# A change to a kernel

A Trainium2 kernel in Tile. Each change is traced through the code before it is run; then its result is given, and at the end why.

## The inputs

From the reference program:

~~~python
D_MODEL = 2048
BATCH = 1
SEQ = 256
DEPTH = 2
N_MIXERS = 2
N_ATTN = (DEPTH + 1) // 2
N_HGRN = DEPTH // 2
ATTN_HEAD_DIM = 64
ATTN_HEADS = D_MODEL // ATTN_HEAD_DIM
ATTN_KV_HEADS = ATTN_HEADS // 8
ATTN_GROUP = ATTN_HEADS // ATTN_KV_HEADS
WINDOW = 128
BLOCK = 128
ATTN_Q_DIM = ATTN_HEADS * ATTN_HEAD_DIM
ATTN_KV_DIM = ATTN_KV_HEADS * ATTN_HEAD_DIM
ATTN_IN_DIM = ATTN_Q_DIM + 2 * ATTN_KV_DIM
ATTN_SCALE = 1.0 / math.sqrt(ATTN_HEAD_DIM)
HGRN_EXPAND = 128
HGRN_HEADS = D_MODEL // HGRN_EXPAND
HGRN_DK = HGRN_EXPAND
HGRN_DV = D_MODEL // HGRN_HEADS
HGRN_FDIM = HGRN_HEADS * HGRN_DK
HGRN_IDIM = HGRN_HEADS * HGRN_DV
HGRN_IN_DIM = 2 * HGRN_FDIM + 2 * HGRN_IDIM
HGRN_SCALE = 1.0 / math.sqrt(HGRN_DK)
CHUNK = 64
D_FF = 4 * D_MODEL
N_MOD = 6
EPS = 1e-6
kernel_name = "hybrid_swa_hgrn2_block"
_first_inputs = setup_inputs
_narrow_inputs = setup_inputs
~~~

The reference program's inputs, by name, type and shape:

~~~text
x: float32 [1, 256, 2048]
c: float32 [1, 2048]
mod_w: float32 [2, 2048, 12288]
mod_b: float32 [2, 12288]
norm_mix: float32 [2, 2048]
norm_mlp: float32 [2, 2048]
attn_w_in: float32 [1, 2048, 2560]
attn_w_out: float32 [1, 2048, 2048]
attn_q_gain: float32 [1, 64]
attn_k_gain: float32 [1, 64]
attn_sinks: float32 [1, 32]
hgrn_w_in: float32 [1, 2048, 8192]
hgrn_w_out: float32 [1, 2048, 2048]
hgrn_o_gain: float32 [1, 16, 128]
hgrn_lb_logits: float32 [2, 2048]
mlp_w1: float32 [2, 2048, 8192]
mlp_w2: float32 [2, 8192, 2048]
~~~

## The kernel

This version passes the check below. Parts that the changes do not touch are left out, as marked.

~~~python
from contextlib import ExitStack
import concourse.bass as bass
import concourse.tile as tile
from concourse import mybir
from concourse._compat import with_exitstack
F32 = mybir.dt.float32
F32R = mybir.dt.float32r
I32 = mybir.dt.int32
AF = mybir.ActivationFunctionType
ALU = mybir.AluOpType
AX = mybir.AxisListType
P = 128
T = 256
D = 2048
KB = 16
F = 8192
NCHUNK = F // D
EPS = 1e-6
HEADS = 32
HD = 64
NQ = 16
# ... lines 22 to 27 stand in the diff
NB = 4
NW = 5
@with_exitstack
def trunk(ctx, tc, a, out):
    nc = tc.nc
    pe, dve, act, sp, pool_q = nc.tensor, nc.vector, nc.scalar, nc.sync, nc.gpsimd
    const = ctx.enter_context(tc.tile_pool(name="const", bufs=1))
    wpool = ctx.enter_context(tc.tile_pool(name="wpool", bufs=NW))
# ... lines 36 to 76 stand in the diff
    dve.tensor_tensor(out=om, in0=l0, in1=l1, op=ALU.max)
    dve.tensor_tensor(out=l0, in0=l0, in1=om, op=ALU.subtract)
    dve.tensor_tensor(out=l1, in0=l1, in1=om, op=ALU.subtract)
    act.activation(out=lbl, in_=lbl, func=AF.Exp)
    dve.tensor_tensor(out=om, in0=l0, in1=l1, op=ALU.add)
# ... lines 82 to 84 left out
    dve.tensor_tensor(out=lb, in0=l0, in1=l1, op=ALU.add)
    dve.tensor_tensor(out=lb, in0=lb, in1=l0, op=ALU.subtract)
    dve.tensor_scalar(out=om, in0=lb, scalar1=-1.0, scalar2=1.0, op0=ALU.mult, op1=ALU.add)
    def rsqrt(v, y, t, b):
        dve.tensor_scalar(out=y.bitcast(I32), in0=v.bitcast(I32), scalar1=-0.5,
                          scalar2=float(0x5F3759DF), op0=ALU.mult, op1=ALU.add)
        dve.tensor_scalar(out=b, in0=v, scalar1=-0.5, scalar2=None, op0=ALU.mult)
        for _ in range(3):
            dve.tensor_tensor(out=t, in0=y, in1=y, op=ALU.mult)
            dve.tensor_tensor(out=t, in0=t, in1=b, op=ALU.mult)
            dve.scalar_tensor_tensor(out=y, in0=t, scalar=1.5, in1=y, op0=ALU.add, op1=ALU.mult)
    seq = []
    wpos = []
    def put(items, mod_items=(), per=None):
        mod_items = list(mod_items)
        n = len(items)
        done = 0
        for i, it in enumerate(items):
            want = -(-len(mod_items) * (i + 1) // n) if per is None else min(len(mod_items), per(i))
            while done < want:
                seq.append(mod_items[done])
                done += 1
            wpos.append(len(seq))
            seq.append(("w", len(wpos) - 1, it))
        seq.extend(mod_items[done:])
    def mods_of(l, which, k0=0, n=KB):
# ... lines 111 to 124 stand in the diff
        if c > 0:
            rest += [a["mlp1a"][(c - 1) * 16 + n] for n in range(16)]
        rest += [a["mlp2"][0, n * NCHUNK + c] for n in range(16)]
    put(rest, mods_of(0, G2) + two(1, SC1, SH1, 0, KB) + mods_of(1, G1))
    put([a["hin"][i] for i in range(64)], (two(1, SC2, SH2, 0, KB))[:26])
    put([a["hout"][n] for n in range(16)], (two(1, SC2, SH2, 0, KB))[26:], per=lambda i: i + 1)
    rest = []
    for c in range(NCHUNK):
        rest += [a["mlp1b"][c * 16 + n] for n in range(16)]
        rest += [a["mlp2"][1, n * NCHUNK + c] for n in range(16)]
    put(rest, mods_of(1, G2), per=lambda i: i // 4 + 1)
# ... lines 136 to 148 stand in the diff
        e = seq[p]
        r = raws.pop(p)
        if e[0] == "m":
# ... lines 152 to 157 stand in the diff
                part = r[:, i * (D // 2):(i + 1) * (D // 2)]
                wh = wpool.tile([P, D // 2], F32R, tag="wh", name="wh")
                wl = wpool.tile([P, D // 2], F32R, tag="wl", name="wl")
                act.copy(out=wh, in_=part)
# ... lines 162 to 172 stand in the diff
            prep_one()
    bg = []
    bgst = {"slot": 0, "n": 0}
    def later(delay, fn):
        bg.append((bgst["slot"] + delay, bgst["n"], fn))
        bgst["n"] += 1
        bg.sort(key=lambda e: (e[0], e[1]))
    def hook():
        bgst["slot"] += 1
        while bg and bg[0][0] <= bgst["slot"]:
            bg.pop(0)[2]()
    def flush():
        while bg:
            hook()
    def mmtile():
        return psum.tile([P, 2 * T], F32, tag="mm", name="mm", bufs=3)
    def wtile(key, kb):
        wh, wl = W[key][kb // KH]
        c = slice((kb % KH) * P, (kb % KH + 1) * P)
        return wh[:, c], wl[:, c]
    def mm_std(op, evac, count=1):
        keys = list(range(st["w"], st["w"] + count))
        ahead(count - 1)
        pss = [mmtile() for _ in keys]
        for kb in range(KB):
            while op[kb] is None:
                hook()
            for i, key in enumerate(keys):
# ... lines 201 to 204 left out
                if (kb * count + i) % 4 == 3:
                    hook()
        for i, key in enumerate(keys):
            evac(pss[i])
            W.pop(key)
        st["w"] += count
        ahead(LAG - 1)
    def three(ps, wh, wl, o, first, last):
        pe.matmul(ps, lhsT=wh, rhs=o[:, :T], start=first, stop=False)
        pe.matmul(ps, lhsT=wh, rhs=o[:, T:2 * T], start=False, stop=False)
        pe.matmul(ps, lhsT=wl, rhs=o[:, :T], start=False, stop=last)
    def mm_u(op, evac):
        key = st["w"]
        ahead(0)
        ps = mmtile()
        for kb in range(KB):
# ... lines 221 to 225 left out
            if kb % 4 == 3:
                hook()
        sc = tmp.tile([P, 1], F32, tag="swc", name="swc", bufs=4)
        dve.tensor_reduce(out=sc, in_=ps[:, T:T + 2], axis=AX.X, op=ALU.add)
        evac(ps[:, :T], sc)
        W.pop(key)
        st["w"] += 1
        ahead(LAG - 1)
    def mm_half(op, half, evac):
        key = st["w"]
        ahead(0)
        ps = mmtile()
        for u in range(2):
            wh, wl = W[key][u]
            for k in range(KH):
                three(ps[:, u * T:(u + 1) * T], wh[:, k * P:(k + 1) * P], wl[:, k * P:(k + 1) * P],
                      op[half * KH + k], k == 0, k == KH - 1)
                if k % 4 == 3:
                    hook()
        evac(ps)
        W.pop(key)
        st["w"] += 1
        ahead(LAG - 1)
    def mm_v(op, half, ps, first, last):
        key = st["w"]
        ahead(0)
        for k in range(KH):
            wh, wl = W[key][k // 4]
            c = slice((k % 4) * T, (k % 4 + 1) * T)
            o = op[half * KH + k]
            for b in range(2):
                f = first and k == 0 and b == 0
                hs = slice(b * P, (b + 1) * P)
                ls = slice(T + b * P, T + (b + 1) * P)
# ... lines 260 to 268 left out
    def wt(cols=T, name="w"):
        return tmp.tile([P, cols], F32, tag="w", name=name, bufs=3)
    def total(ps, out_t):
        t = wt()
        act.copy(out=t, in_=ps[:, T:])
        dve.tensor_tensor(out=out_t, in0=ps[:, :T], in1=t, op=ALU.add)
    def hilo(opt, src_t):
        act.copy(out=opt[:, :T], in_=src_t)
        dve.tensor_tensor(out=opt[:, T:2 * T], in0=src_t, in1=opt[:, :T].bitcast(F32), op=ALU.subtract)
    nstate = {}
    def norm_add(kb):
        sq = wt()
# ... lines 281 to 288 left out
    def norm_rstd():
        ss = psum.tile([P, 2], F32, tag="sm", name="sst", bufs=1)
        for b in range(2):
            pe.matmul(ss[:, b:b + 1], lhsT=nstate["sc"][:, b * P:(b + 1) * P], rhs=quad,
                      start=True, stop=True)
        sm = tmp.tile([P, 8], F32, tag="nsm", name="nsm")
        dve.tensor_scalar(out=sm[:, 0:2], in0=ss, scalar1=1.0 / D, scalar2=EPS,
                          op0=ALU.mult, op1=ALU.add)
        rsqrt(sm[:, 0:2], sm[:, 2:4], sm[:, 4:6], sm[:, 6:8])
        dg = tmp.tile([P, T], F32, tag="dg", name="dg", bufs=1)
        for b in range(2):
            dve.tensor_scalar(out=dg[:, b * P:(b + 1) * P], in0=ident, scalar1=sm[:, 2 + b:3 + b],
                              scalar2=None, op0=ALU.mult)
        nstate["dg"] = dg
    def norm_bcast():
        rb = psum.tile([P, T], F32, tag="sm", name="rb", bufs=1)
        pe.matmul(rb, lhsT=ones, rhs=nstate["dg"], start=True, stop=True)
        rbs = tmp.tile([P, T], F32, tag="rbs", name="rbs", bufs=1)
        act.copy(out=rbs, in_=rb)
        return rbs
# ... lines 309 to 311 left out
    gsc = const.tile([P, 4, KB], F32, tag="gsc", name="gsc")
    def mod_bias(l, which, k0=0, n=KB):
        s = mods[:, l, which * 16 + k0: which * 16 + k0 + n]
        dve.tensor_tensor(out=s, in0=s, in1=modb[:, l, which * 16 + k0: which * 16 + k0 + n],
                          op=ALU.add)
    def mod_prep(l, half, k0=0, n=KB):
        sh, sc = (SH1, SC1) if half == 0 else (SH2, SC2)
        mod_bias(l, sh, k0, n)
        mod_bias(l, sc, k0, n)
        g = l * 2 + half
        dve.scalar_tensor_tensor(out=gsc[:, g, k0:k0 + n],
                                 in0=mods[:, l, sc * 16 + k0: sc * 16 + k0 + n], scalar=1.0,
                                 in1=gains[:, g, k0:k0 + n], op0=ALU.add, op1=ALU.mult)
    def make_h(l, half, rbs, kb, s):
        sh = SH1 if half == 0 else SH2
        g = l * 2 + half
        t = tmp.tile([P, T], F32, tag="ht", name="ht", bufs=2)
        dve.scalar_tensor_tensor(out=t, in0=X[kb], scalar=gsc[:, g, kb:kb + 1], in1=rbs,
                                 op0=ALU.mult, op1=ALU.mult)
        shc = mods[:, l, sh * 16 + kb: sh * 16 + kb + 1]
        h = optile(sets[s], kb)
        act.activation(out=h[:, :T], in_=t, func=AF.Identity, bias=shc)
        dve.scalar_tensor_tensor(out=h[:, T:2 * T], in0=t, scalar=shc, in1=h[:, :T].bitcast(F32),
                                 op0=ALU.add, op1=ALU.subtract)
        return h
    sets = ["h", "o"]
    def optile(s, kb, dt=F32R):
        return xpool.tile([P, 2 * T + 2], dt, tag=f"{s}{kb}", name=f"{s}{kb}")
    def make_u(l, half, kb):
        g = gsc[:, l * 2 + half, kb:kb + 1]
        u = optile(sets[0], kb)
        act.activation(out=u[:, :T], in_=X[kb], func=AF.Copy, scale=g)
        act.copy(out=u[:, T:T + 2], in_=ustate["sw"][:, kb, :].bitcast(F32))
        dve.scalar_tensor_tensor(out=u[:, T + 2:], in0=X[kb], scalar=g, in1=u[:, :T].bitcast(F32),
                                 op0=ALU.mult, op1=ALU.subtract)
        return u
    def start_u(l, half):
        sh = SH1 if half == 0 else SH2
        c = mods[:, l, sh * 16: sh * 16 + KB]
        sw = tmp.tile([P, KB, 2], F32R, tag="sw", name="swt", bufs=1)
        act.copy(out=sw[:, :, 0], in_=c)
        dve.tensor_tensor(out=sw[:, :, 1], in0=c, in1=sw[:, :, 0].bitcast(F32), op=ALU.subtract)
        ustate["sw"] = sw
        ustate["next"] = (l, half)
        ustate["U"] = [None] * KB
    def resid(l, which, n, ps):
        y = wt()
        total(ps, y)
        dve.scalar_tensor_tensor(out=X[n], in0=y, scalar=mods[:, l, which * 16 + n: which * 16 + n + 1],
                                 in1=X[n], op0=ALU.mult, op1=ALU.add)
    def evac_res(l, which, n):
        def f(ps):
            resid(l, which, n, ps)
            finish_x(n)
        return f
    ustate = {"U": None, "next": None}
    def finish_x(n):
        if ustate["next"] is not None:
            ustate["U"][n] = make_u(*ustate["next"], n)
        if n < KB - 1:
            later(2, lambda: norm_add(n))
        elif ustate["next"] is None:
            norm_add(n)
# ... lines 375 to 383 stand in the diff
        dist = ap.tile([P, T], F32, tag="dist", name="dist", bufs=1)
        pool_q.dma_start(out=dist, in_=a["dist"])
        kz = [ap.tile([P, 2, T], F32, tag=f"kz{g}", name=f"kz{g}", bufs=1) for g in range(4)]
        for t in kz:
            dve.memset(t, 0.0)
        vnat = ap.tile([P, 2, T], F32, tag="vnat", name="vnat", bufs=1)
        kqs = ap.tile([P, 1], F32, tag="kqs", name="kqs", bufs=1)
        dve.scalar_tensor_tensor(out=kqs, in0=kq[:, 0:1], scalar=HD ** -0.5, in1=kq[:, 1:2],
                                 op0=ALU.mult, op1=ALU.mult)
        sl = [slice(hh * HD, (hh + 1) * HD) for hh in range(2)]
        cut = [slice(0, P), slice(P, 384)]
        qts = {}
        rq = {}
        def flat(t):
            return t.rearrange("p a b -> p (a b)")
        def head_rstd(sqs):
            ss = psum.tile([P, T], F32, tag="sm", name="ssq", bufs=1)
            for u, sq in enumerate(sqs):
                pe.matmul(ss[32 * u:32 * u + 32, :], lhsT=sel, rhs=sq, start=True, stop=True)
            n = 32 * len(sqs)
            sc = wt()
            act.copy(out=sc[:n], in_=ss[:n])
            box = {}
            def fin():
# ... lines 408 to 414 stand in the diff
                        out=v[:, 0, :m].rearrange("p (u b h) -> p u b h", b=2, h=2)[:, :, b, :],
                        in0=tp[:, b, :n].rearrange("p (u c) -> p u c", c=32)[:, :, :2],
                        scalar1=1.0 / HD, scalar2=EPS, op0=ALU.mult, op1=ALU.add)
                rsqrt(v[:, 0, :m], v[:, 1, :m], v[:, 2, :m], v[:, 3, :m])
                return v[:, 1, :]
            return fin
        def evac_k(ps, part):
            ks = ap.tile([P, 2 * T], F32, tag="qt", name="ks", bufs=3)
            dve.tensor_tensor(out=ks, in0=ps, in1=part, op=ALU.add)
            sq = wt(2 * T)
            act.activation(out=sq, in_=ks, func=AF.Square)
            def f1():
                fin = head_rstd([sq[:, u * T:(u + 1) * T] for u in range(2)])
                later(1, lambda: f2(fin))
            def f2(fin):
                r = fin()
                rx = wt(2 * T)
                dve.tensor_copy(out=rx.rearrange("p (c d) -> p c d", d=HD),
                                in_=r[:, :8].unsqueeze(2).to_broadcast([P, 8, HD]))
                later(1, lambda: f3(rx))
            def f3(rx):
                rb = psum.tile([P, 2 * T], F32, tag="sm", name="rbk", bufs=1)
                for i in range(4):
                    pe.matmul(rb[:, i * P:(i + 1) * P], lhsT=rx[:, i * P:(i + 1) * P], rhs=ident,
# ... lines 439 to 442 left out
                for g in range(4):
                    j, hh = divmod(g, 2)
                    act.copy(out=kz[g][sl[hh], hh, :], in_=kn[sl[hh], j, :])
                    pool_q.dma_start(out=kz[g][sl[1 - hh], 1 - hh, :], in_=kn[sl[hh], j, :])
            later(1, f1)
        def evac_q(i, ps, part):
            qt = ap.tile([P, 2 * T], F32, tag="qt", name="qt", bufs=3)
# ... lines 450 to 478 stand in the diff
            for hh in range(2):
                slope = 2.0 ** (-8.0 * (2 * n + hh + 1) / HEADS)
                bt = tmp.tile([P, T], F32, tag="dg", name="bias", bufs=1)
                act.activation(out=bt, in_=dist, func=AF.Copy, scale=slope)
# ... lines 483 to 489 stand in the diff
                                  in_=L[:, :, cut[b]], axis=AX.X, op=ALU.max)
            dve.tensor_tensor(out=m, in0=m, in1=sink2[:, 4 * n:4 * n + 4], op=ALU.max)
            dve.tensor_scalar(out=nm, in0=m, scalar1=-1.0, scalar2=None, op0=ALU.mult)
            dve.tensor_tensor(out=es, in0=sink2[:, 4 * n:4 * n + 4], in1=m, op=ALU.subtract)
            act.activation(out=es, in_=es, func=AF.Exp)
            for hh in range(2):
                for b in range(2):
                    i = 2 * hh + b
                    act.activation(out=Ls[hh][:, cut[b]], in_=Ls[hh][:, cut[b]], func=AF.Exp,
                                   bias=nm[:, i:i + 1], accum_out=l[:, i:i + 1])
            dve.tensor_tensor(out=l, in0=l, in1=es, op=ALU.add)
            dve.reciprocal(out=ri, in_=l)
# ... lines 502 to 509 stand in the diff
            for hh in range(2):
                pt = psum.tile([P, 384], F32, tag="pt", name="pt", bufs=1)
                for i in range(3):
                    pe.transpose(pt[:, i * P:(i + 1) * P], Ls[hh][:, i * P:(i + 1) * P], ident)
                PT = tmp.tile([P, 384], F32, tag="ht", name="PT", bufs=2)
                act.copy(out=PT, in_=pt)
                PTs.append(PT)
            later(DV, lambda: pair_v(n, PTs))
        def pair_v(n, PTs):
            g = n // 4
            pv = psum.tile([P, T], F32, tag="pv", name="pv", bufs=1)
            vc = slice(g * HD, (g + 1) * HD)
            for hh in range(2):
                pe.matmul(pv[sl[hh], :], lhsT=vnat[:, 0, vc], rhs=PTs[hh][:, :T],
                          start=True, stop=False)
            for hh in range(2):
                pe.matmul(pv[sl[hh], P:], lhsT=vnat[:, 1, vc], rhs=PTs[hh][:, T:],
# ... lines 527 to 530 left out
        parts = []
        for p in range(10):
            part = optile("o", p if p < 6 else p + 6, F32)[:, :2 * T]
            parts.append(part)
            if p == 1:
                ps = mmtile()
# ... lines 537 to 547 stand in the diff
                mm_half(H, 1, lambda ps: evac_k(ps, parts[0]))
            elif p == 1:
                ps = mmtile()
                mm_v(H, 1, ps, True, True)
                dve.tensor_tensor(out=flat(vnat), in0=ps, in1=parts[1], op=ALU.add)
                ahead(LAG - 1)
            else:
                mm_half(H, 1, lambda ps: evac_q(p - 2, ps, parts[p]))
        first_out = {}
# ... lines 557 to 563 stand in the diff
        cnt = iter(range(2))
        mm_std(O, lambda ps: ev0(next(cnt))(ps), count=2)
        flush()
    for n in range(2, KB):
        mm_std(O, evac_res(0, G1, n))
    flush()
    def mlp_layer(l, H, last):
        mp_name = f"mlp{l}"
        with tc.tile_pool(name=mp_name, bufs=1) as mp:
# ... lines 573 to 582 left out
            def evac1(A, n):
                def f(ps):
                    t = wt()
# ... lines 586 to 588 left out
            def evac2(c, n):
                def f(ps):
# ... lines 591 to 594 left out
                    t = wt()
                    act.copy(out=t, in_=ps[:, T:])
                    dve.tensor_tensor(out=acc[n], in0=acc[n], in1=t, op=ALU.add)
                    dve.tensor_tensor(out=acc[n], in0=ps[:, :T], in1=acc[n], op=ALU.add)
                    if c == NCHUNK - 1:
                        dve.scalar_tensor_tensor(
                            out=X[n], in0=acc[n], scalar=mods[:, l, G2 * 16 + n: G2 * 16 + n + 1],
                            in1=X[n], op0=ALU.mult, op1=ALU.add)
                        if last:
                            act.dma_start(out=out[n], in_=X[n])
                        else:
                            finish_x(n)
                return f
            for c in range(NCHUNK):
                A = [None] * KB
# ... lines 610 to 627 stand in the diff
                            t2 = wt(2 * T)
                            dve.tensor_tensor(out=t2, in0=ps, in1=parts[p], op=ALU.add)
                            for u in range(2):
                                relu2(A, 2 * p + u, t2[:, u * T:(u + 1) * T])
                        mm_half(H, 1, ev)
                    n0 = 16
                elif c == 0:
                    H, n0 = start_phase(l, 1, UN,
# ... lines 636 to 638 left out
                        t = A[n]
                        dve.scalar_tensor_tensor(out=t, in0=t, scalar=0.0, in1=t,
                                                 op0=ALU.max, op1=ALU.mult)
                        A[n] = optile(sets[1], n)
                        hilo(A[n], t)
# ... lines 644 to 653 stand in the diff
                    mm_std(A, evac2(c, n))
            flush()
    def start_phase(l, half, count, alloc, sink):
        U = ustate["U"]
        ustate["next"] = None
        sets.reverse()
        H, done, box = [], [], {}
        def more_h(n):
            for k in range(len(H), min(KB, n)):
                H.append(make_h(l, half, box["rbs"], k, 0))
        def s2():
            box["rbs"] = norm_bcast()
        def s1():
            norm_rstd()
            later(NB, s2)
        def s0():
            norm_add(KB - 1)
            later(1, s1)
        later(1, s0)
        def evac():
            while done:
                i, ps, sc = done.pop(0)
                t = alloc(i)
                dve.tensor_tensor(out=t, in0=ps, in1=box["rbs"], op=ALU.mult)
                dve.tensor_scalar(out=t, in0=t, scalar1=sc, scalar2=None, op0=ALU.add)
                sink(i, t)
        for i in range(count):
            mm_u(U, lambda ps, sc: done.append((i, ps, sc)))
# ... lines 682 to 685 left out
        return H, count
# ... lines 687 to 690 left out
    pool_q.dma_start(out=cmask, in_=a["cmask"])
    at = [hp.tile([P, T], F32, tag=f"at{i}", name=f"at{i}") for i in range(2)]
    aps = [psum.tile([P, T], F32, tag="sA", name="A", bufs=2) for _ in range(2)]
# ... lines 694 to 697 left out
    def htile(name, bufs=1, cols=T):
# ... lines 699 to 703 left out
    def f_tile(h):
# ... lines 705 to 707 left out
        c = slice((h % 2) * T, (h % 2 + 1) * T)
# ... lines 709 to 713 left out
    def evac_f(h):
        fl, kk = cur["fl"], cur["kk"]
        if h % 2 == 1:
            act.activation(out=fl, in_=fl, func=AF.Sigmoid)
            for j in (h - 1, h):
                dve.tensor_scalar(out=fk[j][0], in0=fk[j][0], scalar1=om[:, j:j + 1],
                                  scalar2=lb[:, j:j + 1], op0=ALU.mult, op1=ALU.add)
            dve.tensor_scalar(out=kk, in0=fl, scalar1=-1.0, scalar2=1.0, op0=ALU.mult, op1=ALU.add)
            act.activation(out=fl, in_=fl, func=AF.Ln)
            for j in (h - 1, h):
                for b in range(2):
                    blk = fk[j][0][:, b * P:(b + 1) * P]
                    dve.tensor_tensor_scan(out=blk, data0=ones, data1=blk, initial=0.0,
                                           op0=ALU.mult, op1=ALU.add)
    def evac_g(h):
        g = gts[h]
        th = wt()
        act.activation(out=th, in_=g, func=AF.Tanh, scale=0.5)
        dve.scalar_tensor_tensor(out=g, in0=th, scalar=1.0, in1=g, op0=ALU.add, op1=ALU.mult)
        dve.tensor_scalar(out=g, in0=g, scalar1=0.5, scalar2=ogain[:, h:h + 1],
                          op0=ALU.mult, op1=ALU.mult)
    def evac_hq(h, ps):
        q = htile("q", 1)
        total(ps, q)
        th = wt()
        act.activation(out=th, in_=q, func=AF.Tanh, scale=0.5)
        dve.scalar_tensor_tensor(out=q, in0=th, scalar=1.0, in1=q, op0=ALU.add, op1=ALU.mult)
        b, kk = fk.pop(h)
        sc = 0.5 * P ** -0.5
        bp = tmp.tile([P, T], F32, tag="dg", name="bp", bufs=1)
# ... lines 744 to 756 left out
        dve.scalar_tensor_tensor(out=qa, in0=q, scalar=sc, in1=qa, op0=ALU.mult, op1=ALU.mult)
# ... lines 758 to 760 left out
        dve.scalar_tensor_tensor(out=c2(bx)[:, :, 64:], in0=c2(q)[:, :, 64:], scalar=sc,
                                 in1=c2(bx)[:, :, 64:], op0=ALU.mult, op1=ALU.mult)
        dve.tensor_tensor(out=kd, in0=kk[:, :P], in1=kd, op=ALU.mult)
        dve.scalar_tensor_tensor(out=qb, in0=q[:, P:], scalar=sc, in1=qb, op0=ALU.mult, op1=ALU.mult)
        later(5, lambda: stage1(h, qa, ka, bx, kd, qb))
    def stage1(h, qa, ka, bx, kd, qb):
        A = aps[h % 2]
        tp = psum.tile([P, P], F32, tag="pt", name="tp", bufs=1)
        pe.transpose(tp, kd, ident)
# ... lines 770 to 779 left out
        act.copy(out=kt, in_=tp)
        dve.copy_predicated(at[h % 2], cmask, A)
        later(2, lambda: stage2(h, kt, qb))
    def stage2(h, kt, qb):
        vn = vns[h // 2]
        vc = slice((h % 2) * P, (h % 2 + 1) * P)
        up = psum.tile([P, P], F32, tag="pt", name="up", bufs=1)
        pe.matmul(up, lhsT=kt, rhs=vn[:, 0, vc], start=True, stop=True)
        S = htile("S", 1, P)
        act.copy(out=S, in_=up)
        on = psum.tile([P, 2, P], F32, tag="pv", name="on", bufs=1)
# ... lines 791 to 794 left out
        later(1, lambda: stage3(h, on, qb, S))
    def stage3(h, on, qb, S):
        pe.matmul(on[:, 1, :], lhsT=qb, rhs=S, start=False, stop=True)
        sm = tmp.tile([P, 8], F32, tag="hsm", name="hsm", bufs=2)
        ob = tmp.tile([P, T], F32, tag="rbs", name="ob", bufs=1)
        for b in range(2):
            act.activation(out=ob[:, b * P:(b + 1) * P], in_=on[:, b, :], func=AF.Square,
                           accum_out=sm[:, b:b + 1])
        dve.tensor_scalar(out=sm[:, 0:2], in0=sm[:, 0:2], scalar1=1.0 / P, scalar2=EPS,
                          op0=ALU.mult, op1=ALU.add)
        rsqrt(sm[:, 0:2], sm[:, 2:4], sm[:, 4:6], sm[:, 6:8])
        for b in range(2):
            act.activation(out=ob[:, b * P:(b + 1) * P], in_=on[:, b, :], func=AF.Copy,
                           scale=sm[:, 2 + b:3 + b])
        later(3, lambda: stage4(h, ob))
    def stage4(h, ob):
        ot = psum.tile([P, T], F32, tag="sm", name="ot", bufs=1)
        for b in range(2):
            pe.transpose(ot[:, b * P:(b + 1) * P], ob[:, b * P:(b + 1) * P], ident)
# ... lines 814 to 824 left out
    H, n0 = start_phase(1, 0, UN, lambda i: f_tile(i) if i < 2 else g_tile(i - 2),
                        lambda i, t: evac_f(i) if i < 2 else evac_g(i - 2))
    for i in range(n0, 64):
        G, r = divmod(i, 8)
        if r < 2:
            mm_std(H, lambda ps: evac_fg(0, 2 * G + r, ps))
        elif r in (2, 6):
            mm_std(H, lambda ps: evac_fg(2, 2 * G + (r - 2) // 4, ps))
        elif r == 3:
            ps = mmtile()
            mm_v(H, 0, ps, True, False)
            ahead(LAG - 1)
        elif r == 4:
            mm_v(H, 1, ps, False, True)
            vn = hp.tile([P, 2, T], F32, tag="vn", name="vn", bufs=2)
            act.copy(out=vn.rearrange("p a b -> p (a b)"), in_=ps)
            vns[G] = vn
            ahead(LAG - 1)
# ... lines 843 to 849 stand in the diff
    mm_std(O, lambda ps: evac_res(1, G1, next(cnt))(ps), count=2)
    flush()
    hpool.close()
    for n in range(2, KB):
        mm_std(O, evac_res(1, G1, n))
    flush()
    mlp_layer(1, None, True)
def layout(inputs):
    import numpy as np
    def units(w, nk):
        k, n = w.shape
        u = w.reshape(nk, KB, P, n // P, P).transpose(3, 0, 2, 1, 4)
        return np.ascontiguousarray(u.reshape((n // P) * nk, P, D))
# ... lines 863 to 874 stand in the diff
        return np.ascontiguousarray(v.reshape(2, n // 2, P, D))
    def vpairs(w):
        v = w.reshape(2, KB // 2, P, w.shape[1] // T, T).transpose(3, 0, 2, 1, 4)
        return np.ascontiguousarray(v.reshape(-1, 2, P, D))
    win = i["attn_w_in"][0]
    kp = halves(units(win[:, D:D + T], 1))
    qp = halves(units(win[:, :D], 1))
    vp = vpairs(win[:, D + T:]).transpose(1, 0, 2, 3)
    r["ain"] = np.concatenate([kp, vp, qp], 1)
    r["aout"] = units(i["attn_w_out"][0], 1)
    hu = units(i["hgrn_w_in"][0], 1)
    hv = vpairs(i["hgrn_w_in"][0][:, 2 * D:3 * D])
    hs = []
    for h in range(0, HG, 2):
        hs += [hu[16 + h], hu[17 + h], hu[48 + h], hv[h // 2, 0], hv[h // 2, 1], hu[h],
               hu[49 + h], hu[h + 1]]
    r["hin"] = np.stack(hs)
    r["hout"] = units(i["hgrn_w_out"][0], 1)
    m1 = units(i["mlp_w1"][0], 1)
    r["m1h"] = halves(m1[:16])
    r["mlp1a"] = np.ascontiguousarray(m1[16:])
# ... lines 896 to 911 stand in the diff
    cur = np.where(ok, -(q - s), -3e38)
    prev = np.where(s > q, -(q + P - s), -3e38)
    r["dist"] = np.concatenate([prev, cur], 1).astype(f)
    cm = np.arange(P)[:, None] <= np.arange(P)[None, :]
    r["cmask"] = np.concatenate([cm, cm], 1).astype(np.int32)
    return r
def kernel(**inputs):
    import numpy as np
# ... lines 920 to 924 left out
    for name, v in r.items():
        key = f"in_{name}_dram"
        arrays[key] = v
        a[name] = nc.dram_tensor(key, v.shape, mybir.dt.from_np(v.dtype), kind="ExternalInput").ap()
# ... lines 929 to 932 left out
    o = np.asarray(res.results[0]["out_dram"]).reshape(D, T)
    return np.ascontiguousarray(o.T).reshape(1, T, D)
~~~

## The check

Each version is built for the chip and then run in the instruction-level simulator with its race detector on. The run must end, and the outputs must be finite and agree with the reference within bounds. A version can fail by a data race, a semaphore race, a deadlock, NaN or inf, wrong values, a read of memory that it has not written, or a refusal by the build. The simulator fills memory that was never written with NaN and refuses most reads of bytes that still belong to an earlier tile. Tile gives a tile its slot at its first write; tiles of one tag take their slots in the order in which the code first writes them, while other ready work may be reordered; a deadlock over slots is found when the kernel is built.

## Change 1, to the kernel above

~~~diff
--- before.py
+++ after.py
@@ -22,6 +22,7 @@
 HG = 16
 NRAW = 5
 LAG = 2
+GA = 12
 DT = 3
 DV = 1
 UN = 3
@@ -36,41 +37,34 @@
     xpool = ctx.enter_context(tc.tile_pool(name="xpool", bufs=1))
     tmp = ctx.enter_context(tc.tile_pool(name="tmp", bufs=2))
     psum = ctx.enter_context(tc.tile_pool(name="psum", bufs=1, space=bass.MemoryType.PSUM))
-    def cload(name, shape, src, dt=F32, eng=None):
-        t = const.tile(shape, dt, tag=name, name=name)
-        (eng or act).dma_start(out=t, in_=src)
-        return t
+    cst = const.tile([P, 547], F32, tag="cst", name="cst")
+    sp.dma_start(out=cst, in_=a["cst"])
     cond = const.tile([P, D], F32, tag="cond", name="cond")
-    X = [xpool.tile([P, T], F32, tag=f"x{k}", name=f"x{k}") for k in range(KB)]
-    modb = cload("modb", [P, 2, 96], a["mod_b"])
-    gains = cload("gains", [P, 4, KB], a["gains"])
-    for k in range(KB):
-        act.dma_start(out=X[k], in_=a["x"][k])
-    kq = cload("kq", [P, 2], a["kq"])
-    ogain = cload("ogain", [P, HG], a["ogain"])
-    lbl = cload("lbl", [P, 2, HG], a["lbl"])
-    sink2 = const.tile([P, 2 * HEADS], F32, tag="sink2", name="sink2")
-    act.dma_start(out=sink2, in_=a["sink2"].to_broadcast([P, 2 * HEADS]))
-    ident = cload("ident", [P, P], a["ident"], eng=pool_q)
-    sel = cload("sel", [P, 32], a["sel"], eng=pool_q)
-    quad = cload("quad", [P, 1], a["quad"], eng=pool_q)
+    xt = [xpool.tile([P, 4, T], F32, tag=f"x{k}", name=f"x{k}") for k in range(4)]
+    X = [xt[k // 4][:, k % 4, :] for k in range(KB)]
+    ccol, ident, sel = cst[:, 0:16], cst[:, 16:144], cst[:, 144:176]
+    kq, ogain, sink2 = cst[:, 176:178], cst[:, 178:194], cst[:, 194:258]
+    lbl = cst[:, 258:290].rearrange("p (a b) -> p a b", a=2)
+    gains = cst[:, 290:354].rearrange("p (a b) -> p a b", a=4)
+    modb = cst[:, 354:546].rearrange("p (a b) -> p a b", a=2)
+    quad = cst[:, 546:547]
     ones = const.tile([P, P], F32, tag="ones", name="ones")
     dve.memset(ones, 1.0)
     epsc = const.tile([P, 1], F32, tag="epsc", name="epsc")
     dve.memset(epsc, EPS)
     mods = const.tile([P, 2, 96], F32, tag="mods", name="mods")
-    crow = wpool.tile([P, D], F32, tag="raw", name="crow", bufs=NRAW)
-    sp.dma_start(out=crow[:1, :], in_=a["c"])
-    cth = wpool.tile([P, D], F32, tag="raw", name="cth", bufs=NRAW)
-    act.activation(out=cth[:1, :], in_=crow[:1, :], func=AF.Tanh, scale=0.5)
-    dve.tensor_scalar(out=cth[:1, :], in0=cth[:1, :], scalar1=0.5, scalar2=0.5,
-                      op0=ALU.mult, op1=ALU.add)
-    dve.tensor_tensor(out=crow[:1, :], in0=crow[:1, :], in1=cth[:1, :], op=ALU.mult)
+    cth = const.tile([P, KB], F32, tag="cth", name="cth")
+    act.activation(out=cth, in_=ccol, func=AF.Tanh, scale=0.5)
+    dve.tensor_scalar(out=cth, in0=cth, scalar1=0.5, scalar2=0.5, op0=ALU.mult, op1=ALU.add)
+    dve.tensor_tensor(out=ccol, in0=ccol, in1=cth, op=ALU.mult)
     for i in range(4):
-        c = slice(i * 512, (i + 1) * 512)
+        cd = tmp.tile([P, 4, P], F32, tag="w", name="cd", bufs=3)
+        for j in range(4):
+            dve.tensor_scalar(out=cd[:, j, :], in0=ident, scalar1=ccol[:, 4 * i + j:4 * i + j + 1],
+                              scalar2=None, op0=ALU.mult)
         cb = psum.tile([P, 2 * T], F32, tag="mm", name="cb", bufs=3)
-        pe.matmul(cb, lhsT=ones[:1, :], rhs=crow[:1, c], start=True, stop=True)
-        act.copy(out=cond[:, c], in_=cb)
+        pe.matmul(cb, lhsT=ones, rhs=cd, start=True, stop=True)
+        act.copy(out=cond[:, i * 2 * T:(i + 1) * 2 * T], in_=cb)
     lb = const.tile([P, HG], F32, tag="lb", name="lb")
     om = const.tile([P, HG], F32, tag="om", name="om")
     l0, l1 = lbl[:, 0, :], lbl[:, 1, :]
@@ -111,14 +105,19 @@
         return [("m", l, which * 16 + j) for j in range(k0, k0 + n)]
     def two(l, w1, w2, k0, n):
         return [e for p in zip(mods_of(l, w1, k0, n), mods_of(l, w2, k0, n)) for e in p]
+    def gsets(sets_, base):
+        return [("g", l, w * 16 + k, q, a["mod_g"][base + s, q])
+                for s, (l, w, k) in enumerate(sets_) for q in range(4)]
     SH1, SC1, G1, SH2, SC2, G2 = range(6)
     KH = KB // 2
     seq += two(0, SC1, SH1, 0, KH)
-    put([a["ain"][0, i] for i in range(10)])
-    seq += two(0, SC1, SH1, KH, KH)
-    put([a["ain"][1, i] for i in range(10)], mods_of(0, G1))
-    put([a["aout"][n] for n in range(16)], two(0, SC2, SH2, 0, KH))
-    put([a["m1h"][0, i] for i in range(8)], two(0, SC2, SH2, KH, KH), per=lambda i: 2 * i)
+    put([a["ain"][0, i] for i in range(10)], two(0, SC1, SH1, KH, KH), per=lambda i: (3 * i) // 2)
+    put([a["ain"][1, i] for i in range(10)],
+        gsets([(0, G1, 4 * s) for s in range(4)], 0), per=lambda i: 4 * ((i + 1) // 2) if i < 9 else 16)
+    put([a["aout"][n] for n in range(16)],
+        gsets([(0, w, k) for k in (0, 4) for w in (SC2, SH2)], 4) + two(0, SC2, SH2, KH, KH),
+        per=lambda i: GA if i < 2 else GA + (i - 1) * (32 - GA) // 14)
+    put([a["m1h"][0, i] for i in range(8)])
     put([a["m1h"][1, i] for i in range(8)])
     rest = []
     for c in range(NCHUNK):
@@ -136,13 +135,17 @@
     raws = {}
     st = {"load": 0, "prep": 0, "w": 0}
     W = {}
+    ready = set()
     def load_to(p):
         while st["load"] <= p and st["load"] < len(seq):
             e = seq[st["load"]]
             r = wpool.tile([P, D], F32, tag="raw", name="raw", bufs=NRAW)
-            sp.dma_start(out=r, in_=a["mod_w"][e[1], e[2]] if e[0] == "m" else e[2])
+            sp.dma_start(out=r, in_=a["mod_w"][e[1], e[2]] if e[0] == "m" else e[-1])
             raws[st["load"]] = r
             st["load"] += 1
+    load_to(1)
+    for k in range(4):
+        sp.dma_start(out=xt[k], in_=a["x"][k])
     def prep_one():
         p = st["prep"]
         load_to(p)
@@ -152,6 +155,8 @@
             dve.tensor_tensor_reduce(out=r, in0=r, in1=cond, scale=1.0, scalar=0.0,
                                      op0=ALU.mult, op1=ALU.add,
                                      accum_out=mods[:, e[1], e[2]:e[2] + 1])
+        elif e[0] == "g":
+            gemv(*e[1:4], r)
         else:
             W[e[1]] = []
             for i in range(2):
@@ -162,11 +167,54 @@
                 dve.tensor_tensor(out=wl, in0=part, in1=wh.bitcast(F32), op=ALU.subtract)
                 W[e[1]].append((wh, wl))
         st["prep"] += 1
+        if e[0] == "m":
+            ready.add(e[1:])
         load_to(p + NRAW)
-    def prep_mods(l, last):
-        n = next(i for i, e in enumerate(seq) if e[0] == "m" and e[1:] == (l, last))
-        while st["prep"] <= n:
-            prep_one()
+    def gemv(l, col, q, r):
+        if q == 0:
+            st["gv"] = mmtile()
+        gv = st["gv"]
+        for k in range(4):
+            pe.matmul(gv[32 * k:32 * k + 32, :], lhsT=cst[:, 4 * q + k:4 * q + k + 32],
+                      rhs=r[:, k * 2 * T:(k + 1) * 2 * T], start=(q == 0), stop=(q == 3))
+        if q == 3:
+            row = wt(2 * T)
+            act.copy(out=row, in_=gv)
+            def fin():
+                tp = psum.tile([P, 4, P], F32, tag="sm", name="gt", bufs=1)
+                for j in range(4):
+                    pe.transpose(tp[:, j, :], row[:, j * P:(j + 1) * P], ident)
+                dve.tensor_reduce(out=mods[:, l, col:col + 4],
+                                  in_=tp.rearrange("p j (g c) -> p j g c", c=32)[:, :, :, 0],
+                                  axis=AX.X, op=ALU.add)
+                ready.update((l, col + j) for j in range(4))
+            later(1, fin)
+    def prep_mods(l, which, upto=KB):
+        while any((l, which * 16 + k) not in ready for k in range(upto)):
+            if any(e[0] == "m" and e[1:] == (l, which * 16 + k) or e[0] == "g" and e[1] == l
+                   and 0 <= which * 16 + k - e[2] < 4
+                   for k in range(upto) for e in seq[st["prep"]:]):
+                prep_one()
+            else:
+                hook()
+    class Feed:
+        def __init__(self, l, half, rbs):
+            self.a, self.k, self.H = (l, half, rbs), 0, []
+        def poll(self, upto=KB):
+            l, half, rbs = self.a
+            while self.k < upto and all((l, w * 16 + self.k + j) in ready for j in range(2)
+                                        for w in ((SH1, SC1) if half == 0 else (SH2, SC2))):
+                mod_prep(l, half, self.k, 2)
+                for j in range(2):
+                    self.H.append(make_h(l, half, rbs, self.k + j, 0))
+                self.k += 2
+        def need(self, upto):
+            while self.k < upto:
+                l, half, _ = self.a
+                sh, sc = (SH1, SC1) if half == 0 else (SH2, SC2)
+                prep_mods(l, sh, self.k + 2)
+                prep_mods(l, sc, self.k + 2)
+                self.poll(upto)
     def ahead(extra):
         w = min(st["w"] + extra, len(wpos) - 1)
         while st["prep"] <= wpos[w]:
@@ -375,9 +423,9 @@
     for k in range(KB):
         norm_add(k)
     rbs = norm_finish()
-    prep_mods(0, SH1 * 16 + KH - 1)
-    mod_prep(0, 0, 0, KH)
-    H = [make_h(0, 0, rbs, k, 0) for k in range(KH)]
+    feed = Feed(0, 0, rbs)
+    feed.need(KH)
+    H = feed.H
     ahead(LAG - 1)
     O = [None] * KB
     with tc.tile_pool(name="attn", bufs=2) as ap:
@@ -408,7 +456,7 @@
                 tp = psum.tile([P, 2, P], F32, tag="sm", name="sst", bufs=1)
                 for b in range(2):
                     pe.transpose(tp[:, b, :n], sc[:n, b * P:(b + 1) * P], ident[:n, :n])
-                v = ap.tile([P, 4, 16], F32, tag="qw", name="qw", bufs=1)
+                v = ap.tile([P, 4, 8], F32, tag="qw", name="qw", bufs=2)
                 m = 2 * n // 16
                 for b in range(2):
                     dve.tensor_scalar(
@@ -450,29 +498,26 @@
             dve.tensor_tensor(out=qt, in0=ps, in1=part, op=ALU.add)
             sq = wt(2 * T)
             act.activation(out=sq, in_=qt, func=AF.Square)
-            g, half = divmod(i, 2)
             for u in range(2):
                 qts[2 * i + u] = qt[:, u * T:(u + 1) * T]
-            sqs = rq.setdefault(("sq", g), [])
-            sqs += [sq[:, u * T:(u + 1) * T] for u in range(2)]
-            if half == 1:
-                def f1():
-                    fin = head_rstd(sqs)
-                    later(1, lambda: f2(fin))
-                def f2(fin):
-                    rq[g] = fin()
-                    for j in range(4):
-                        later(2 * j, lambda n=4 * g + j: pair(n))
-                later(1, f1)
+            sqs = [sq[:, u * T:(u + 1) * T] for u in range(2)]
+            def f1():
+                fin = head_rstd(sqs)
+                later(1, lambda: f2(fin))
+            def f2(fin):
+                rq[i] = fin()
+                for j in range(2):
+                    later(1 + 2 * j, lambda n=2 * i + j: pair(n))
+            later(1, f1)
         def pair(n):
-            g, r = divmod(n, 4)
+            g, r = n // 4, n % 2
             qt = qts.pop(n)
             S1 = psum.tile([P, 2, T], F32, tag="sA", name="S1", bufs=2)
             S0 = psum.tile([P, 2, P], F32, tag="sA", name="S0", bufs=2)
             pe.matmul(S0, lhsT=qt[:, :P], rhs=kz[g][:, :, :P], start=True, stop=True)
             pe.matmul(S1, lhsT=qt[:, P:], rhs=kz[g], start=True, stop=True)
             Ss = [S0, S1]
-            sm = ap.tile([P, 8, 4], F32, tag="asm", name="asm", bufs=2)
+            sm = ap.tile([P, 5, 4], F32, tag="asm", name="asm", bufs=2)
             m, nm, es, l, ri = (sm[:, i, :] for i in range(5))
             L = ap.tile([P, 2, 384], F32, tag="L", name="L", bufs=2)
             Ls = [L[:, hh, :] for hh in range(2)]
@@ -483,7 +528,7 @@
                 for b in range(2):
                     c = 4 * r + 2 * b + hh
                     dve.scalar_tensor_tensor(out=Ls[hh][:, cut[b]], in0=Ss[b][:, hh, :],
-                                             scalar=rq[g][:, c:c + 1], in1=bt[:, P * (1 - b):],
+                                             scalar=rq[n // 2][:, c:c + 1], in1=bt[:, P * (1 - b):],
                                              op0=ALU.mult, op1=ALU.add)
             for b in range(2):
                 dve.tensor_reduce(out=m.rearrange("p (h b) -> p h b", b=2)[:, :, b],
@@ -502,8 +547,12 @@
             for hh in range(2):
                 for b in range(2):
                     i = 2 * hh + b
-                    dve.tensor_scalar(out=Ls[hh][:, cut[b]], in0=Ls[hh][:, cut[b]],
-                                      scalar1=ri[:, i:i + 1], scalar2=None, op0=ALU.mult)
+                    if b == 0:
+                        act.activation(out=Ls[hh][:, cut[b]], in_=Ls[hh][:, cut[b]], func=AF.Copy,
+                                       scale=ri[:, i:i + 1])
+                    else:
+                        dve.tensor_scalar(out=Ls[hh][:, cut[b]], in0=Ls[hh][:, cut[b]],
+                                          scalar1=ri[:, i:i + 1], scalar2=None, op0=ALU.mult)
             later(DT, lambda: pair_t(n, Ls))
         def pair_t(n, Ls):
             PTs = []
@@ -537,11 +586,11 @@
                 mm_v(H, 0, ps, True, True)
                 act.copy(out=part, in_=ps)
                 ahead(LAG - 1)
+                feed.poll()
             else:
                 mm_half(H, 0, lambda ps: act.copy(out=part, in_=ps))
-        prep_mods(0, SH1 * 16 + KB - 1)
-        mod_prep(0, 0, KH, KH)
-        H += [make_h(0, 0, rbs, k, 0) for k in range(KH, KB)]
+                feed.poll()
+        feed.need(KB)
         ahead(LAG - 1)
         for p in range(10):
             if p == 0:
@@ -557,7 +606,6 @@
         def ev0(j):
             def f(ps):
                 if j == 0:
-                    prep_mods(0, G1 * 16 + KB - 1)
                     mod_bias(0, G1)
                 evac_res(0, G1, j)(ps)
             return f
@@ -610,18 +658,17 @@
                 n0 = 0
                 if c == 0 and l == 0:
                     rbs = norm_finish()
-                    prep_mods(0, SH2 * 16 + KH - 1)
-                    mod_prep(0, 1, 0, KH)
-                    H = [make_h(0, 1, rbs, k, 0) for k in range(KH)]
+                    feed = Feed(0, 1, rbs)
+                    feed.need(KH)
+                    H = feed.H
                     ahead(LAG - 1)
                     parts = []
                     for p in range(8):
                         part = mp.tile([P, 2 * T], F32, tag=f"acc{p}", name=f"part{p}")
                         parts.append(part)
                         mm_half(H, 0, lambda ps: act.copy(out=part, in_=ps))
-                    prep_mods(0, SH2 * 16 + KB - 1)
-                    mod_prep(0, 1, KH, KH)
-                    H += [make_h(0, 1, rbs, k, 0) for k in range(KH, KB)]
+                        feed.poll()
+                    feed.need(KB)
                     ahead(LAG - 1)
                     for p in range(8):
                         def ev(ps):
@@ -644,10 +691,11 @@
                 for n in range(n0, 16):
                     mm_std(H, evac1(A, n))
                 if c == NCHUNK - 1:
-                    prep_mods(l, G2 * 16 + KB - 1)
+                    prep_mods(l, G2)
                     mod_bias(l, G2)
                     if not last:
-                        prep_mods(1, SH1 * 16 + KB - 1)
+                        prep_mods(1, SH1)
+                        prep_mods(1, SC1)
                         mod_prep(1, 0)
                         start_u(1, 0)
                 for n in range(16):
@@ -843,7 +891,8 @@
         else:
             mm_std(H, lambda ps: evac_hq(2 * G + (r - 5) // 2, ps))
     mod_bias(1, G1)
-    prep_mods(1, SH2 * 16 + KB - 1)
+    prep_mods(1, SH2)
+    prep_mods(1, SC2)
     mod_prep(1, 1)
     start_u(1, 1)
     cnt = iter(range(2))
@@ -863,12 +912,14 @@
     f = np.float32
     i = {k: np.asarray(v) for k, v in inputs.items()}
     r = {}
-    r["x"] = np.ascontiguousarray(i["x"][0].T.reshape(KB, P, T))
-    r["c"] = np.ascontiguousarray(i["c"].reshape(1, D))
+    r["x"] = np.ascontiguousarray(i["x"][0].T.reshape(4, 4, P, T).transpose(0, 2, 1, 3))
+    cst = [i["c"].reshape(KB, P).T, np.eye(P, dtype=f)]
+    def gset(col):
+        g = i["mod_w"][0][:, col * P:(col + 4) * P].reshape(4, 4, P, 2 * T)
+        return g.transpose(0, 2, 1, 3).reshape(4, P, D)
+    r["mod_g"] = np.stack([gset(c) for c in (32, 36, 40, 44, 64, 48, 68, 52)])
     r["mod_w"] = np.ascontiguousarray(i["mod_w"].transpose(0, 2, 1).reshape(2, 96, P, D))
-    r["mod_b"] = np.ascontiguousarray(i["mod_b"].reshape(2, 96, P).transpose(2, 0, 1))
     gs = np.stack([i["norm_mix"][0], i["norm_mlp"][0], i["norm_mix"][1], i["norm_mlp"][1]])
-    r["gains"] = np.ascontiguousarray(gs.reshape(4, KB, P).transpose(2, 0, 1))
     def halves(u):
         n = u.shape[0]
         v = u.reshape(n // 2, 2, P, 2, D // 2).transpose(3, 0, 2, 1, 4)
@@ -896,16 +947,17 @@
     r["mlp1b"] = units(i["mlp_w1"][1], 1)
     r["mlp2"] = np.stack([units(i["mlp_w2"][l], NCHUNK) for l in range(2)])
     kg, qg = i["attn_k_gain"][0], i["attn_q_gain"][0]
-    r["kq"] = np.ascontiguousarray(np.stack([np.concatenate([kg, kg]), np.concatenate([qg, qg])], 1))
-    r["sink2"] = np.ascontiguousarray(np.repeat(i["attn_sinks"][0], 2).reshape(1, 2 * HEADS))
-    r["ogain"] = np.ascontiguousarray(i["hgrn_o_gain"][0].T)
-    r["lbl"] = np.ascontiguousarray(i["hgrn_lb_logits"].reshape(2, HG, P).transpose(2, 0, 1))
-    r["ident"] = np.eye(P, dtype=f)
     sel = np.zeros((P, 32), f)
     sel[:HD, 0] = 1
     sel[HD:, 1] = 1
-    r["sel"] = sel
-    r["quad"] = (np.arange(P) % 32 == 0).astype(f).reshape(P, 1)
+    cst += [sel, np.stack([np.concatenate([kg, kg]), np.concatenate([qg, qg])], 1),
+            i["hgrn_o_gain"][0].T,
+            np.broadcast_to(np.repeat(i["attn_sinks"][0], 2), (P, 2 * HEADS)),
+            i["hgrn_lb_logits"].reshape(2, HG, P).transpose(2, 0, 1).reshape(P, 2 * HG),
+            gs.reshape(4, KB, P).transpose(2, 0, 1).reshape(P, 4 * KB),
+            i["mod_b"].reshape(2, 96, P).transpose(2, 0, 1).reshape(P, 192),
+            (np.arange(P) % 32 == 0).astype(f).reshape(P, 1)]
+    r["cst"] = np.concatenate(cst, 1)
     q = np.arange(P)[:, None]
     s = np.arange(P)[None, :]
     ok = s <= q
~~~

### Trace

1. Inventory, in diff order.
 - Constant `GA = 12`.
 - Constants move into one `cst` tile [128, 547]. X becomes four tiles [P, 4, T]. `cth` leaves tag `raw`. `cd` (tag `w`) feeds the `cb` matmuls.
 - `gsets` adds "g" entries to `seq`. The `put` calls for ain, aout and m1h change their spacing.
 - `ready`, an early `load_to(1)`, and the X loads on SP.
 - `prep_one` gains a "g" branch. `gemv` takes one PSUM `mm` tile per group, one `w` tile (`row`, 2 KiB) and one `sm` PSUM tile (`gt`).
 - `prep_mods` and `Feed` replace position-based preparation.
 - `qw` becomes [P,4,8] with bufs 2. `evac_q` now makes its sums per unit. `pair` indexes `rq[n // 2]`. `asm` is smaller. One normalisation moves to ACT.
 - Poll and need calls, `ev0` without `prep_mods`, the MLP and HGRN `prep_mods` calls, and the host layout.

2. Are the packed columns right? Host order is c 16, eye 128, sel 32, kq 2, ogain 16, sinks 64, lbl 32, gains 64, mod_b 192, quad 1. Running ends are 16, 144, 176, 178, 194, 258, 290, 354, 546, 547, which match the slices. X: host reshape (4,4,P,T) transposed to (4,P,4,T) gives X[k] = `xt[k//4][:, k%4, :]`. Both are consistent.

3. `cond`: `cd[:, j, :]` is ident scaled by ccol column 4i+j. With lhsT=ones, each output row holds c[(4i+j)*128 + m]. rhs has 512 columns, one bank. The in-place write to `ccol` comes before `gemv` reads it, and Tile orders that pair. Correct.

4. `gemv` arithmetic. `lhsT=cst[:, 4*q+k:4*q+k+32]` has silu(c) block 4q+k as column 0; the other columns are written, finite values (q=3,k=3 reads columns 15 to 46). Outputs start at partitions 0, 32, 64 and 96, so each `start` at q=0 clears its own quadrant only. That agrees with the Trainium skill's PSUM page, where `first_mm` clears bank × quadrants written. `gset` yields (q, p, k, c), matching `r[:, k*512:...]`. Host columns 32,36,40,44,64,48,68,52 match G1 at 0,4,8,12 and then SC2,SH2,SC2,SH2. The reduce takes `tp[:, j, 32g]`, [P,4,4] to [P,4]. Values are correct.

5. Per-unit rstd: n = 64, m = 8, index 4u+2b+h. `pair` uses r = n%2 = u, so c = 4r+2b+hh matches. `evac_k` reads `r[:, :8]`, which is all written.

6. Does `ev0` read G1 before it exists? The ain half-1 spacing gives 0,4,4,8,8,12,12,16 for i = 0..7, so all sixteen "g" entries precede unit 17. Their `fin` calls run at the next hook, well before the first aout evacuation. The removed `prep_mods` is not needed.

7. `Feed`: each pair is biased once, because `self.k` advances by 2. The 16 "m" entries of ain half 0 all sit before w10, and `ahead` has passed them when `need(KB)` runs. Tiles h8 to h15 are made early, while parts occupy o0 to o5 and o12 to o15, so no overlap arises.

8. Slots of tag `mm` (3). Groups are contiguous except the fourth aout group: want is 12 (i=0,1), 13, 14, 16 for i=2,3,4. Its `gv` spans one unit, so two tiles are live. It closes.

9. Slots of tag `w` (bufs=3). `row = wt(2 * T)` is written inside `prep_one`, yet read only in `fin`, deferred by `later(1, fin)`. How many rows can be written before a hook? `ahead` is `while st["prep"] <= wpos[w]` with `prep_one()` and no hook. Normally one group falls in a call. For aout, `per=lambda i: GA if i < 2` puts 12 entries, three groups, between w19 and w20.

10. When are they prepared? After unit 17, `ahead(1)` stops at wpos[19]. Unit 18 is p=8 of half 1: `mm_half` calls `evac_q(6, ...)`, then st["w"]=19, then `ahead(LAG - 1)` runs to wpos[20]. So all 12 entries run in that one call.

11. Code order there, with no hook between:
 - `evac_q`: `sq = wt(2 * T)` is A, its reader deferred by `later(1, f1)`;
 - rows B, C, D by three `act.copy(out=row, in_=gv)`, each with `later(1, fin)`.
 That is four `w` tiles for three slots. Is this alone fatal? No: D may wait until A is released. A's readers are the `head_rstd` matmuls into `ss`, which need only the `sm` slot and can be scheduled while D's copy waits.

12. Next hook, unit 19. All four entries have the same slot and are sorted by number, so f1 runs first, then fin B, fin C, fin D. f1 calls `head_rstd`: `ss` (tag `sm`, bufs=1), two matmuls reading A, then `sc = wt()` and `act.copy(out=sc[:n], in_=ss[:n])`. First-write order for `w` is A, B, C, D, sc. For `sm` it is ss, gt(B), gt(C), gt(D).

13. Following the slots: the matmuls finish, A is freed, D takes its slot. Now B, C and D fill all three. The copy into `sc` needs one of them released. Each is released only by the transposes of its `fin`, which write `gt` in the single `sm` slot. That slot is held by `ss` until its last reader, the very copy into `sc`. Hence sc waits for B, B waits for gt(B), gt(B) waits for ss, ss waits for sc. Can reordering help? gt(B) cannot be first written ahead of ss, nor sc ahead of D, within their tags. No other reader frees a row. The cycle is closed.

14. Would two groups fit? A, B, C are live, and sc takes A's slot after the matmuls, so the chain drains. The earlier single groups (units 11 to 17) are therefore safe; the three-group batch is what closes the cycle.

15. Remaining places. `prep_mods(1, SH2)` reaches the same last entry as before. Calls for SC1 and SC2 are found ready. The new ACT `Copy` with a [P,1] scale is legal. SBUF growth is slight: the X total is unchanged, and `asm` shrinks. Lines 527 to 530 are left out, but they could only add users of the slots.

16. Weighing: arithmetic, layout and readiness all hold. The cycle between tag `w` (3 slots) and tag `sm` (1 slot) depends on code order only, so it is present on every schedule and should be found when the kernel is built, ahead of any numerical comparison. The forecast is a deadlock over slots.

Verdict before the run: it deadlocks (chance of passing: 6 in 100).

### Result

The version deadlocked.

~~~text
DeadlockException: Deadlock detected!
Tile gt_2592 (needed by I-2593, InstMatmult from kernel.py::186) is waiting for a slot of tag 'sm' of pool 'psum' (bufs=1); all of that tag's slots are held by ssq_2587.
Tile bias_2681 (needed by I-2682, InstActivation from kernel.py::527) is waiting for a slot of tag 'dg' of pool 'tmp' (bufs=1); all of that tag's slots are held by bias_2677.
Tile S0_2750 (needed by I-2751, InstMatmult from kernel.py::517) is waiting for a slot of tag 'sA' of pool 'psum' (bufs=2); all of that tag's slots are held by S0_2672, S1_2671.
Tile w_2590 (needed by I-2591, InstTensorCopy from kernel.py::453) is waiting for a slot of tag 'w' (without tag= or offset=, a tile's tag is its name) of pool 'tmp' (bufs=3); all of that tag's slots are held by w_2468, w_2495, w_2522.
Tile mm_3057 (needed by I-3058, InstMatmult from kernel.py::250) is waiting for a slot of tag 'mm' (without tag= or offset=, a tile's tag is its name) of pool 'psum' (bufs=3); all of that tag's slots are held by mm_2739, mm_2740, mm_3016.
Tile wh_3043 (needed by I-3045, InstTensorCopy from kernel.py::166) is waiting for a slot of tag 'wh' (without tag= or offset=, a tile's tag is its name) of pool 'wpool' (bufs=5); all of that tag's slots are held by wh_2530, wh_2733, wh_3023, wh_3027, wh_3039.
Tile raw_3221 (needed by I-3222, InstDMACopy from kernel.py::143) is waiting for a slot of tag 'raw' (without tag= or offset=, a tile's tag is its name) of pool 'wpool' (bufs=5); all of that tag's slots are held by raw_2534, raw_3031, raw_3047, raw_3117, raw_3177.
If the tiles on a line above must be live at the same time, raise bufs= for their tag or give some of them another tag.
  line 982, in kernel: with tile.TileContext(nc) as tc:
~~~

## Trying a fix

Steps 9 to 13 found this cycle: w_2468, w_2495 and w_2522 fit the rows, w_2590 `sc`, and gt_2592 waits on ssq_2587. A repair must keep deferred rows from piling up; calling `fin` inside `gemv` does so for any batch and keeps `GA`.

~~~diff
--- before.py
+++ after.py
@@ -189,5 +189,5 @@
                                   axis=AX.X, op=ALU.add)
                 ready.update((l, col + j) for j in range(4))
-            later(1, fin)
+            fin()
     def prep_mods(l, which, upto=KB):
         while any((l, which * 16 + k) not in ready for k in range(upto)):
~~~

Each row is now read by its transposes before the next row is written, so besides the pending `sq` only one row must be live, and every `gt` precedes `ss` in tag `sm`. No printed `sm` tile waits for a deferred reader when `gemv` runs. No memory is added and `ready` is only set sooner. What remains is a second fault behind the deadlock: a left-out line or the four-quadrant accumulation in `gv`. Chance of passing: 85 in 100.

The patched version passed the check.

The pass confirms that calling `fin` inside `gemv` cures the fault in the check; the patched version was not run on a chip. Of the change it gives up only the one-hook gap between a row's copy and its transposes. "must keep deferred rows from piling up" is too strong: the message also offers more `bufs` or another tag, neither tried. The printed code shows no other fault to mend.

## Why change 1 failed

The deciding rule is that tiles of one tag take their slots in the code order of their first writes, so two tags can each wait for the other's reader whatever the schedule. The check's text states that order, and that a deadlock over slots is found when the kernel is built. Before the change, "m" entries were reduced in place in their `raw` tile by `tensor_tensor_reduce`, so preparing them took neither a `w` tile nor the `sm` slot.

On a chip. The build stops while the instructions are being ordered, so no program exists and nothing reaches a chip.

The trace in hindsight. The forecast was right, by the real cause. Step 13 decided it: "sc waits for B, B waits for gt(B), gt(B) waits for ss, ss waits for sc". Steps 9 to 12 supply the count, and it holds on recount: 12 entries, three rows, one `sq` before them and one `sc` after.

Step 14, that two groups would drain, was not run as a batch between two hooks. Step 15 touches left-out lines without resting the finding on them. The pass of the patched version, with only `later(1, fin)` changed, supports the conclusions of steps 2 to 8 on layout, arithmetic and the `mm` slots; it does not test the hook timing in step 6, since `fin` no longer waits for a hook.

To carry over. When a change defers the reader of a rotating tile to a hook, count how many such tiles one hook-free call can write. Then follow code order to see whether an older deferred function takes the single PSUM slot and next needs a slot of that same rotating tag.
